# A change to a kernel

A Trainium2 kernel in Tile. Each change is traced through the code before it is run; then its result is given, and at the end why.

## The inputs

From the reference program:

~~~python
D_MODEL = 1024
BATCH = 1
SEQ = 1024
DEPTH = 2
GRID_W = 64
CTX_LEN = 256
N_MIXERS = 2
RET_HEADS = 4
RET_QK_DIM = D_MODEL // RET_HEADS
RET_V_DIM = 2 * D_MODEL // RET_HEADS
RET_CHUNK = 128
DECAY_EXP_FWD = 5.0
DECAY_EXP_BWD = 5.5
ROPE_BASE = 10000.0
CONV_WIDTH = 3
FFN_HIDDEN = -(-8 * D_MODEL // (3 * 256)) * 256
N_RET_LAYERS = (DEPTH + N_MIXERS - 1) // N_MIXERS
N_CONV_LAYERS = DEPTH // N_MIXERS
EPS = 1e-6
kernel_name = "hybrid_retention_shortconv_dit"
_drawn_inputs = setup_inputs
def setup_inputs(seed: int = 0) -> dict:
    key = jax.random.key(seed)
    ks = jax.random.split(key, 20)
    D, F = D_MODEL, FFN_HIDDEN
    nrm = jax.random.normal
    f32 = jnp.float32
    return {
        "x": nrm(ks[0], (BATCH, SEQ, D), f32),
        "c": nrm(ks[1], (BATCH, D), f32),
        "ctx": nrm(ks[2], (BATCH, CTX_LEN, D), f32),
        "c_ctx": nrm(ks[3], (D,), f32),
        "ada_w": nrm(ks[4], (DEPTH, D, 6 * D), f32) * (0.5 * D ** -0.5),
        "ada_b": nrm(ks[5], (DEPTH, 6 * D), f32) * 0.02,
        "norm_mix": 1.0 + 0.02 * nrm(ks[6], (DEPTH, D), f32),
        "norm_ffn": 1.0 + 0.02 * nrm(ks[7], (DEPTH, D), f32),
        "ret_w_qkvg": nrm(ks[8], (N_RET_LAYERS, D, 6 * D), f32) * D ** -0.5,
        "ret_w_o": nrm(ks[9], (N_RET_LAYERS, 2 * D, D), f32) * (2 * D) ** -0.5,
        "conv_w_in": nrm(ks[10], (N_CONV_LAYERS, D, 3 * D), f32) * D ** -0.5,
        "conv_w": nrm(ks[11], (N_CONV_LAYERS, CONV_WIDTH, D), f32) * CONV_WIDTH ** -0.5,
        "conv_w_out": nrm(ks[12], (N_CONV_LAYERS, D, D), f32) * D ** -0.5,
        "ffn_w1": nrm(ks[13], (DEPTH, D, F), f32) * D ** -0.5,
        "ffn_w3": nrm(ks[14], (DEPTH, D, F), f32) * D ** -0.5,
        "ffn_w2": nrm(ks[15], (DEPTH, F, D), f32) * F ** -0.5,
        "final_norm": 1.0 + 0.02 * nrm(ks[16], (D,), f32),
    }
def setup_inputs(seed=0):
    import zlib
    import numpy as np
    out = dict(_drawn_inputs(seed))
    spreads = {}
    factors = {'norm_mix': 3.885, 'norm_ffn': 6.457, 'final_norm': 2.85}
    for name, (base, spread) in spreads.items():
        noise = np.random.default_rng([zlib.crc32(name.encode()), seed]).standard_normal(out[name].shape)
        drawn = base * np.exp(spread * noise) if base else spread * noise
        out[name] = __import__('jax').numpy.asarray(drawn.astype(out[name].dtype))
    for name, factor in factors.items():
        out[name] = (out[name] * factor).astype(out[name].dtype)
    return out
~~~

## The kernel

This version passes the check below.

~~~python
from collections import deque
from contextlib import ExitStack
import numpy as np
import concourse.bass as bass
import concourse.tile as tile
from concourse import mybir
from concourse._compat import with_exitstack
from concourse.masks import make_identity
F32 = mybir.dt.float32
F32R = mybir.dt.float32r
I32 = mybir.dt.int32
AF = mybir.ActivationFunctionType
ALU = mybir.AluOpType
P = 128
D = 1024
T = 1024
CTX = 256
TB = 512
NTB = T // TB
KT = D // P
HEADS = 4
DK = 256
DV = 512
NCH = T // P
NCX = CTX // P
FH = 2816
FT = FH // P
EPS = 1e-6
R_O = ((0, 6), (6, 6), (12, 4))
R_F = ((0, 6), (6, 6), (12, 6), (18, 4))
R_C = ((0, 4), (4, 4))
C_ADAB = 0
C_NMIX = 96
C_NFFN = 112
C_FIN = 128
C_CONV = 136
N_COLS = 160
N_UNITS = 38
N_EXTRA = 6
N_TILES = 13
@with_exitstack
def hybrid_kernel(ctx: ExitStack, tc: tile.TileContext, a: dict):
    nc = tc.nc
    const = ctx.enter_context(tc.tile_pool(name="const", bufs=1))
    up = ctx.enter_context(tc.tile_pool(name="up", bufs=N_UNITS))
    tp = ctx.enter_context(tc.tile_pool(name="tp", bufs=N_TILES))
    sm = ctx.enter_context(tc.tile_pool(name="sm", bufs=4))
    dr = ctx.enter_context(tc.tile_pool(name="dr", bufs=1, space=bass.MemoryType.DRAM))
    pp = ctx.enter_context(
        tc.tile_pool(name="pp", bufs=8, space=bass.MemoryType.PSUM, reuse_waits="tile")
    )
    def unit():
        return up.tile([P, 2, 512], F32R, tag="u", name="u")
    def raw():
        return up.tile([P, 1024], F32, tag="u", name="raw")
    def ttile():
        return tp.tile([P, 512], F32, tag="t", name="tt")
    first_phase = ExitStack()
    extra = {"e": first_phase.enter_context(tc.tile_pool(name="ep", bufs=N_EXTRA))}
    def raw2():
        return extra["e"].tile([P, 1024], F32, tag="e", name="raw2")
    def next_phase():
        first_phase.close()
        extra["l"] = ctx.enter_context(tc.tile_pool(name="lp", bufs=2 * N_EXTRA))
    def ttile2():
        return extra["l"].tile([P, 512], F32, tag="l", name="t2")
    def bank():
        return pp.tile([P, 512], F32, tag="p", name="ps")
    cols = const.tile([P, N_COLS], F32, name="cols")
    nc.sync.dma_start(cols, a["cols"])
    cc = const.tile([P, KT, 2], F32, name="cc")
    nc.sync.dma_start(cc, a["cc"])
    sc = const.tile([P, KT, 2], F32, name="sc")
    nc.scalar.activation(sc, cc, AF.Silu)
    ident = const.tile([P, P], F32, name="ident")
    make_identity(nc, ident)
    ones = const.tile([P, P], F32, name="ones")
    nc.vector.memset(ones, 1.0)
    hooks = deque()
    def unit_done(n=1):
        for _ in range(n):
            if hooks:
                hooks.popleft()()
    def flush():
        while hooks:
            hooks.popleft()()
    def nothing():
        pass
    def split(dst_hi, dst_lo, src, eng=None):
        nc.scalar.copy(dst_hi, src)
        (eng or nc.vector).tensor_sub(dst_lo, src, dst_hi.bitcast(F32))
    def mm3(ps, w_hi, w_lo, x_hi, x_lo, first, last, group=True):
        kw = {} if group else {"skip_group_check": True}
        nc.tensor.matmul(ps, w_hi, x_lo, start=first, stop=False, **kw)
        nc.tensor.matmul(ps, w_lo, x_hi, start=False, stop=False, **kw)
        nc.tensor.matmul(ps, w_hi, x_hi, start=False, stop=last, **kw)
    def rsqrt(dst, v, n):
        s = sm.tile([P, 8], I32, tag="rs_i", name="rs_i")
        nc.vector.tensor_scalar(
            s[:, :n], v.bitcast(I32), 1, None, op0=ALU.logical_shift_right
        )
        nc.vector.tensor_scalar(
            dst.bitcast(I32), s[:, :n], -1, 1597463007, op0=ALU.mult, op1=ALU.add
        )
        for _ in range(3):
            u = sm.tile([P, 8], F32, tag="rs_u", name="rs_u")
            nc.vector.tensor_tensor(u[:, :n], dst, dst, op=ALU.mult)
            nc.vector.scalar_tensor_tensor(
                u[:, :n], u[:, :n], -0.5, v, op0=ALU.mult, op1=ALU.mult
            )
            nc.vector.scalar_tensor_tensor(
                dst, u[:, :n], 1.5, dst, op0=ALU.add, op1=ALU.mult
            )
    def to_scale(s, gain):
        nc.vector.scalar_tensor_tensor(s, s, 1.0, gain, op0=ALU.add, op1=ALU.mult)
    def ada_raw(i, b):
        out = []
        for half in range(2):
            r = raw()
            nc.sync.dma_start(r, a["ada_w"][i, b, :, half * 1024 : (half + 1) * 1024])
            out += [r[:, k * 256 : (k + 1) * 256] for k in range(4)]
        return out
    mods = {
        (i, n): const.tile([P, KT], F32, name=f"ada_{i}_{n}")
        for i, n in ((0, 2), (0, 4), (0, 3), (0, 5), (1, 1), (1, 0), (1, 2), (1, 4), (1, 3), (1, 5))
    }
    gains = {(0, 4): C_NFFN, (1, 1): C_NMIX + 8, (1, 4): C_NFFN + 8}
    todo = deque((i, n, b) for i, n in mods for b in range(4))
    def ada_next():
        if not todo:
            return
        i, n, b = todo.popleft()
        r = ada_raw(i, n * 4 + b)
        box = []
        def rows(k0, k1):
            if k0 == 0:
                box.append(ttile()[:, :256])
                nc.vector.tensor_scalar(box[0], r[0], sc[:, 0, 0:1], None, op0=ALU.mult)
            for kt in range(max(k0, 1), k1):
                nc.vector.scalar_tensor_tensor(
                    box[0], r[kt], sc[:, kt, 0:1], box[0], op0=ALU.mult, op1=ALU.add
                )
        def over_partitions():
            ps = bank()
            for j in range(2):
                nc.tensor.matmul(
                    ps[:, j : j + 1], box[0][:, j * P : (j + 1) * P], ones[:, 0:1],
                    start=True, stop=True,
                )
            o = C_ADAB + i * 48 + n * 8 + b * 2
            out = mods[i, n][:, b * 2 : b * 2 + 2]
            nc.vector.tensor_tensor(out, ps[:, :2], cols[:, o : o + 2], op=ALU.add)
            if (i, n) in gains:
                to_scale(out, cols[:, gains[i, n] + b * 2 : gains[i, n] + b * 2 + 2])
        hooks.extend([nothing] + [lambda k=k: rows(k, k + 2) for k in range(0, KT, 2)])
        hooks.extend([nothing, over_partitions])
    def urgent(work):
        hooks.extendleft(reversed(work))
    def ada_both(i, chunk, mid=nothing):
        cps = bank()
        for half in range(2):
            ps = bank()
            for e in range(2):
                r = ada_raw(i, chunk * 4 + half * 2 + e)
                for kt in range(KT):
                    nc.tensor.matmul(
                        ps[:2, e * 256 : (e + 1) * 256], sc[:, kt], r[kt],
                        start=kt == 0, stop=kt == KT - 1,
                    )
            row = ttile()
            nc.scalar.copy(row[:2], ps[:2])
            if half == 0:
                mid()
            for n in range(4):
                c = half * 4 + n
                nc.tensor.transpose(
                    cps[:, 2 * c : 2 * c + 2], row[:2, n * P : (n + 1) * P], ident[:2, :2]
                )
        out = const.tile([P, KT, 2], F32, name=f"adab_{i}_{chunk}")
        o = C_ADAB + i * 48 + chunk * 8
        nc.vector.tensor_tensor(
            out, cps[:, : 2 * KT].rearrange("p (k v) -> p k v", v=2),
            cols[:, o : o + 8].unsqueeze(2).to_broadcast([P, KT, 2]), op=ALU.add,
        )
        return out
    def sq_add(acc, h, first, n=512, eng=nc.vector):
        if first:
            nc.scalar.activation(acc[:, :n], h, AF.Square)
        else:
            s = ttile()
            nc.scalar.activation(s[:, :n], h, AF.Square)
            eng.tensor_tensor(acc[:, :n], acc[:, :n], s[:, :n], op=ALU.add)
    def rstd_diag(acc, n):
        nb = n // P
        ps = bank()
        for j in range(nb):
            nc.tensor.matmul(
                ps[:, j : j + 1], acc[:, j * P : (j + 1) * P], ones[:, 0:1],
                start=True, stop=True,
            )
        v = sm.tile([P, 8], F32, tag="rs_v", name="rs_v")
        nc.vector.tensor_scalar(
            v[:, :nb], ps[:, :nb], 1.0 / D, EPS, op0=ALU.mult, op1=ALU.add
        )
        y = sm.tile([P, 8], F32, tag="rs_y", name="rs_y")
        rsqrt(y[:, :nb], v[:, :nb], nb)
        dg = ttile()
        for j in range(nb):
            nc.vector.tensor_scalar(
                dg[:, j * P : (j + 1) * P], ident, y[:, j : j + 1], None, op0=ALU.mult
            )
        return dg
    def spread(dg, n):
        rb = bank()
        nc.tensor.matmul(rb[:, :n], ones, dg[:, :n], start=True, stop=True)
        return rb
    def modulated(dst_hi, dst_lo, h, s, sh, rb, n, eng=None):
        nc.vector.scalar_tensor_tensor(
            h, h, s, rb[:, :n], op0=ALU.mult, op1=ALU.mult
        )
        if eng is None:
            nc.scalar.activation(dst_hi, h, AF.Identity, bias=sh)
            nc.vector.scalar_tensor_tensor(
                dst_lo, h, sh, dst_hi.bitcast(F32), op0=ALU.add, op1=ALU.subtract
            )
        else:
            nc.scalar.activation(h, h, AF.Identity, bias=sh)
            split(dst_hi, dst_lo, h, eng)
    def load_raw(src, nk, alloc=raw):
        out = []
        for j in range(2):
            r = alloc()
            nc.sync.dma_start(r[:, : nk * P], src[:, j * nk * P : (j + 1) * nk * P])
            out.append(r)
        return out
    def load_pair(src, nk, other=()):
        raws = load_raw(src, nk)
        out = {}
        u, used = None, 4
        for j in range(2):
            kt = 0
            while kt < nk:
                if used == 4:
                    u, used = unit(), 0
                n = min(4 - used, nk - kt)
                s = slice(used * P, (used + n) * P)
                split(
                    u[:, 0, s], u[:, 1, s], raws[j][:, kt * P : (kt + n) * P],
                    nc.gpsimd if len(out) // 4 in other else nc.vector,
                )
                for k in range(n):
                    c = slice((used + k) * P, (used + k + 1) * P)
                    out[kt + k, j] = (u[:, 0, c], u[:, 1, c])
                used += n
                kt += n
        return out
    def product(xs, w, nk, tb, j):
        ps = bank()
        for kt in range(nk):
            x = xs[kt, tb]
            mm3(ps, *w[kt, j], x[:, 0], x[:, 1], kt == 0, kt == nk - 1)
        return ps
    def linear(xs, nk, blocks, tokens_first=False, between=None, pops=1):
        def one(w, tb, consume):
            for j in range(2):
                consume(j, tb, product(xs, w, nk, tb, j), False)
                unit_done(pops)
        ws = {}
        def weights(n):
            if n < len(blocks) and n not in ws:
                src = blocks[n][0]
                ws[n] = src if isinstance(src, dict) else load_pair(src, nk)
        weights(0)
        if tokens_first:
            for tb in range(NTB):
                for n, (_, consume, *_) in enumerate(blocks):
                    weights(n + 1)
                    one(ws[n], tb, consume)
                if between is not None:
                    between(tb)
        else:
            for n, (_, consume, *_) in enumerate(blocks):
                weights(n + 1)
                for tb in range(NTB):
                    one(ws[n], tb, consume)
    def from_dram(xs, src, k0, n, tbs=range(NTB)):
        for tb in tbs:
            for k in range(n):
                if (k, tb) not in xs:
                    t = ttile()
                    nc.sync.dma_start(t, src(k0 + k, tb))
                    x = unit()
                    split(x[:, 0], x[:, 1], t)
                    xs[k, tb] = x
    S_X = {4: "21-11", 5: "22", 2: "11", 3: "12-22", 1: "11+22", 6: "11+12", 7: "21+22"}
    S_W = {4: "22", 5: "11+12", 2: "21+22", 3: "11", 1: "11+22", 6: "21-11", 7: "12-22"}
    S_ORDER = (4, 5, 2, 3, 1, 6, 7)
    S_AHEAD = 4
    def combined(parts, name, eng):
        if len(name) == 2:
            return parts[name]
        t = ttile()
        op = ALU.add if name[2] == "+" else ALU.subtract
        eng.tensor_tensor(t, parts[name[:2]], parts[name[3:]], op=op)
        return t
    def s_operand(xs, b, n, kt):
        name = S_X[n]
        parts = {f"{i + 1}{j + 1}": (kt + 4 * i, j) for i in range(2) for j in range(2)}
        if name in parts and parts[name] in xs:
            return xs[parts[name]]
        t = combined(
            {k: b[v] for k, v in parts.items()}, name, nc.gpsimd if kt % 2 else nc.vector
        )
        u = unit()
        split(u[:, 0], u[:, 1], t)
        return u
    def strassen(xc, blocks, tail, alloc=raw):
        seq = [(p, n) for p in range(len(blocks)) for n in S_ORDER]
        raws, ws = {}, {}
        def load(p):
            if p < len(blocks) and p not in raws:
                r = load_raw(blocks[p][0], KT, alloc)
                raws[p] = {
                    f"{j + 1}{i + 1}": r[j][:, i * 512 : (i + 1) * 512]
                    for i in range(2) for j in range(2)
                }
        def weight(i):
            if i < len(seq):
                p, n = seq[i]
                t = combined(raws[p], S_W[n], nc.vector)
                u = unit()
                split(u[:, 0], u[:, 1], t)
                ws[i] = u
        ahead = [lambda: load(0)] + [lambda i=i: weight(i) for i in range(S_AHEAD)]
        return ahead, lambda: strassen_products(xc, blocks, tail, seq, ws, load, weight)
    def strassen_products(xc, blocks, tail, seq, ws, load, weight):
        banks, m = {}, {}
        for i, (p, n) in enumerate(seq):
            consume = blocks[p][1]
            if n == S_ORDER[0]:
                load(p + 1)
                blocks[p][2]()
            if i == len(seq) - tail[0]:
                tail[1]()
            while i not in ws:
                hooks.popleft()()
            weight(i + S_AHEAD)
            first = {4: "v", 5: "z", 1: "x", 6: "y"}.get(n)
            where = first or {2: "v", 3: "z", 7: "x"}[n]
            if first:
                banks[where] = bank()
            ps, w = banks[where], ws.pop(i)
            for kt in range(4):
                c = slice(kt * P, (kt + 1) * P)
                x = xc[n][kt]
                mm3(
                    ps, w[:, 0, c], w[:, 1, c], x[:, 0], x[:, 1],
                    first is not None and kt == 0, kt == 3, False,
                )
            if n in (4, 5, 1):
                m[n] = ttile()
                nc.scalar.copy(m[n], ps)
            if n == 2:
                consume(1, 0, ps, False)
            if n == 3:
                consume(0, 1, ps, False)
                nc.vector.tensor_sub(m[4], m[4], m[5])
                nc.vector.tensor_add(m[5], m[4], ps)
                nc.vector.tensor_sub(m[5], m[5], banks["v"])
            if n == 1:
                nc.vector.tensor_add(m[5], m[5], m[1])
            if n == 6:
                nc.vector.tensor_add(m[5], m[5], ps)
                consume(1, 1, m[5], True)
            if n == 7:
                nc.vector.tensor_add(m[4], m[4], ps)
                consume(0, 0, m[4], True)
            unit_done()
    def spilled(name, *counts, shape=(P, 512)):
        if not counts:
            return dr.tile(list(shape), F32, name=name)
        return [spilled(f"{name}_{i}", *counts[1:], shape=shape) for i in range(counts[0])]
    q_d = spilled("q_d", HEADS, 2, NTB)
    k_d = spilled("k_d", HEADS, (NCH + NCX) // 2)
    v_d = spilled("v_d", HEADS, NCH + NCX)
    g_d = spilled("g_d", HEADS, NCH)
    s_d = spilled("s_d", HEADS, NTB)
    og_d = spilled("og_d", HEADS, NTB, shape=(P, 4, 512))
    u_d = spilled("u_d", FT, NTB)
    h_d = spilled("h_d", KT, NTB)
    def piece(src):
        out = []
        for e in range(2):
            r = raw2()
            nc.sync.dma_start(r, src[:, e * 1024 : (e + 1) * 1024])
            out += [r[:, :512], r[:, 512:]]
        return out
    def in_parts(src):
        u = unit()
        split(u[:, 0], u[:, 1], src)
        return u
    ct = [ttile() for _ in range(KT // 2)]
    for t, src in zip(ct, a["cxT"]):
        nc.scalar.dma_start(t, src)
    ch = [ct[kt // 2][:, (kt % 2) * CTX : (kt % 2 + 1) * CTX] for kt in range(KT)]
    acc = ttile()
    for kt, h in enumerate(ch):
        sq_add(acc, h, kt == 0, CTX)
    box = {}
    s1 = ada_both(0, 1, lambda: box.update(dg=rstd_diag(acc, CTX)))
    to_scale(s1, cols[:, C_NMIX : C_NMIX + 8].unsqueeze(2).to_broadcast([P, KT, 2]))
    ctx_blocks = [a["w_kc"][0, j] for j in range(2)]
    ctx_blocks += [a["w_v"][h // 2, h % 2] for h in range(HEADS)]
    c_raws, c_ws = {}, {}
    def ctx_load(n):
        if n < 2 * len(ctx_blocks):
            c_raws[n] = piece(ctx_blocks[n // 2][n % 2])
    def ctx_weight(b, kt):
        if b < len(ctx_blocks):
            c_ws[b, kt] = in_parts(c_raws[2 * b + kt // 4][kt % 4])
    def middle():
        rb = spread(box["dg"], CTX)
        for kt, h in enumerate(ch):
            nc.vector.scalar_tensor_tensor(
                h, h, s1[:, kt, 1:2], rb[:, :CTX], op0=ALU.mult, op1=ALU.mult
            )
        ctx_load(0)
        ctx_load(1)
        for kt in range(4):
            ctx_weight(0, kt)
    sh1 = ada_both(0, 0, middle)
    ac = {}
    for kt, h in enumerate(ch):
        if kt % 2 == 0:
            x = unit()
        ac[kt] = x[:, :, (kt % 2) * CTX : (kt % 2 + 1) * CTX]
        sh = sh1[:, kt, 1:2]
        nc.scalar.activation(ac[kt][:, 0], h, AF.Identity, bias=sh)
        nc.vector.scalar_tensor_tensor(
            ac[kt][:, 1], h, sh, ac[kt][:, 0].bitcast(F32), op0=ALU.add, op1=ALU.subtract
        )
    xr = [raw() for _ in range(KT)]
    xt = {(kt, tb): xr[kt][:, tb * TB : (tb + 1) * TB] for kt in range(KT) for tb in range(NTB)}
    xc = {n: {} for n in S_ORDER}
    def load_x(tb):
        for kt in range(KT):
            nc.sync.dma_start(xt[kt, tb], a["xT"][kt, tb])
    def x_hooks(tb):
        box = {}
        def sq(k2):
            if k2 == 0:
                box["acc"] = ttile()
            for kt in (2 * k2, 2 * k2 + 1):
                sq_add(box["acc"], xt[kt, tb], kt == 0, TB, nc.gpsimd)
        def diag():
            box["dg"] = rstd_diag(box["acc"], TB)
        def mod(k2):
            if k2 == 0:
                box["rb"] = spread(box["dg"], TB)
            for kt in (2 * k2, 2 * k2 + 1):
                h = xt[kt, tb]
                nc.vector.scalar_tensor_tensor(
                    h, h, s1[:, kt, 0:1], box["rb"], op0=ALU.mult, op1=ALU.mult
                )
                nc.scalar.activation(h, h, AF.Identity, bias=sh1[:, kt, 0:1])
        out = [lambda k2=k2: sq(k2) for k2 in range(4)] + [diag]
        return out + [lambda k2=k2: mod(k2) for k2 in range(4)]
    def x_operand(n, kt):
        xc[n][kt] = s_operand({}, xt, n, kt)
    def operand_hooks(n):
        return [lambda kt=kt: x_operand(n, kt) for kt in range(4)]
    kdec = const.tile([P, HEADS, NCH + NCX, 2], F32, name="kdec")
    nc.scalar.dma_start(kdec, a["kdec"])
    odec = const.tile([P, HEADS, 2], F32, name="odec")
    nc.scalar.dma_start(odec, a["odec"])
    lg = [
        [float(np.float32(np.log1p(-np.exp2(-e - h)))) for e in (5.0, 5.5)]
        for h in range(HEADS)
    ]
    steps = NCX + NCH
    vs, qh, kh, sh, st, s_hl, part, loaded, gates = {}, {}, {}, {}, {}, {}, {}, {}, {}
    ss = [sm.tile([P, NCH], F32, name=f"ss{h}", bufs=1) for h in range(HEADS)]
    ys = [sm.tile([P, NCH], F32, name=f"ys{h}", bufs=1) for h in range(HEADS)]
    def chunk(n, d):
        return NCH + n if n < NCX else (n - NCX if d == 0 else NCH + NCX - 1 - n)
    def get(key, src):
        if key not in loaded:
            t = ttile()
            nc.sync.dma_start(t, src)
            loaded[key] = t
    def load_update(h, n, d):
        c = chunk(n, d)
        get(("k", h, c // 2, d), k_d[h][c // 2])
        get(("v", h, c), v_d[h][c])
    def load_read(h, n, d):
        c = chunk(n, d)
        for m in range(2):
            get(("q", h, c // 4, m), q_d[h][m][c // 4])
        if d == 0:
            get(("s", h, c // 4), s_d[h][c // 4])
            get(("v", h, c), v_d[h][c])
    def value(h, c):
        if (h, c) not in vs:
            v = loaded["v", h, c]
            t = unit()
            nc.scalar.copy(t[:, 0], v)
            nc.gpsimd.tensor_sub(t[:, 1], v, t[:, 0].bitcast(F32))
            vs[h, c] = t
    def prepare_update(h, n, d):
        c = chunk(n, d)
        k = loaded["k", h, c // 2, d][:, (c % 2) * DK : (c % 2 + 1) * DK]
        kd = kdec[:, h, c, d : d + 1]
        t = tp.tile([P, 2, DK], F32R, tag="t", name="kh")
        nc.scalar.activation(t[:, 0], k, AF.Copy, scale=kd)
        nc.vector.scalar_tensor_tensor(
            t[:, 1], k, kd, t[:, 0].bitcast(F32), op0=ALU.mult, op1=ALU.subtract
        )
        kh[h, n, d] = t
        value(h, c)
    def prepare_read(h, n, d):
        if d == 0:
            value(h, chunk(n, d))
    def prepare_queries(h, n, d):
        c = chunk(n, d)
        if (h, c // 4) not in qh:
            qh[h, c // 4] = []
            for m in range(2):
                t = unit()
                split(t[:, 0], t[:, 1], loaded["q", h, c // 4, m])
                qh[h, c // 4].append(t)
        if d == 0 and (h, c // 4) not in sh:
            t = unit()
            split(t[:, 0], t[:, 1], loaded["s", h, c // 4])
            sh[h, c // 4] = t
    def update(h, n, d):
        c = chunk(n, d)
        if n == 0:
            st[d] = [bank(), bank()]
        v, k = vs[h, c], kh[h, n, d]
        for m in range(2):
            mm3(
                st[d][m], k[:, 0, m * P : (m + 1) * P], k[:, 1, m * P : (m + 1) * P],
                v[:, 0], v[:, 1], n == 0, True, n == 0,
            )
        if n >= NCX - 1:
            f = float(np.exp((n - NCX + 1) * P * lg[h][d]))
            s_hl[d] = []
            for m in range(2):
                s = unit()
                nc.scalar.activation(s[:, 0], st[d][m], AF.Copy, scale=f)
                nc.vector.scalar_tensor_tensor(
                    s[:, 1], st[d][m], f, s[:, 0].bitcast(F32),
                    op0=ALU.mult, op1=ALU.subtract,
                )
                s_hl[d].append(s)
    def read(h, n, d):
        c = chunk(n, d)
        q = qh[h, c // 4]
        t0 = slice((c % 4) * P, (c % 4 + 1) * P)
        ops = bank()
        for m in range(2):
            mm3(
                ops, q[m][:, 0, t0], q[m][:, 1, t0],
                s_hl[d][m][:, 0], s_hl[d][m][:, 1], m == 0, m == 1 and d == 1,
            )
        if d == 0:
            v, s = vs[h, c], sh[h, c // 4]
            mm3(ops, s[:, 0, t0], s[:, 1, t0], v[:, 0], v[:, 1], False, True)
        od = odec[:, h, d : d + 1]
        if (h, c) not in part:
            ob = ttile2()
            nc.scalar.activation(ob, ops, AF.Copy, scale=od)
            part[h, c] = ob
            return
        o = part[h, c]
        nc.vector.scalar_tensor_tensor(o, ops, od, o, op0=ALU.mult, op1=ALU.add)
        sq = ttile()
        nc.scalar.activation(sq, o, AF.Square, accum_out=ss[h][:, c : c + 1])
    def rms(h):
        vv = sm.tile([P, 8], F32, tag="rs_v", name="rs_v")
        nc.vector.tensor_scalar(vv, ss[h], 1.0 / DV, EPS, op0=ALU.mult, op1=ALU.add)
        rsqrt(ys[h], vv, NCH)
    def gate(h, c):
        if c < NCH:
            gt = ttile()
            nc.sync.dma_start(gt, g_d[h][c])
            gates[h, c] = gt
    def finish(h, c):
        gt = gates[h, c]
        nc.vector.scalar_tensor_tensor(
            gt, part[h, c], ys[h][:, c : c + 1], gt, op0=ALU.mult, op1=ALU.mult
        )
        ot = bank()
        for b in range(4):
            nc.tensor.transpose(ot[:, b * P : (b + 1) * P], gt[:, b * P : (b + 1) * P], ident)
        og = ttile()
        nc.scalar.copy(og, ot)
        t0 = (c % 4) * P
        nc.scalar.dma_start(
            og_d[h][c // 4][:, :, t0 : t0 + P], og.rearrange("p (b t) -> p b t", b=4)
        )
        gate(h, c + 2)
    def og_of(k, tb):
        return og_d[k // 4][tb][:, k % 4]
    seq = [(None, (0, 0))]
    for h in range(HEADS):
        for n in range(1, steps):
            nxt = (h, n) if n < steps - 1 else ((h + 1, 0) if h + 1 < HEADS else None)
            seq.append(((h, n) if n >= NCX else None, nxt))
    def ahead(i, on_read, on_update, d):
        if i < len(seq):
            if seq[i][0] is not None:
                on_read(*seq[i][0], d)
            if seq[i][1] is not None:
                on_update(*seq[i][1], d)
    def start():
        for i in range(3):
            for d in range(2):
                ahead(i, load_read, load_update, d)
        for d in range(2):
            ahead(0, prepare_read, prepare_update, d)
    def no_update(h, n, d):
        pass
    def ctx_out(b, t, ps):
        out = ttile()
        nc.scalar.copy(out, ps)
        if b >= 2:
            nc.scalar.dma_start(v_d[b - 2][NCH + t], out)
            return
        for e in range(2):
            nc.scalar.dma_start(
                k_d[2 * b + e][NCH // 2][:, t * DK : (t + 1) * DK], out[:, e * DK : (e + 1) * DK]
            )
    def ctx_layer(tail):
        load_x(0)
        ctx_load(2)
        load_x(1)
        for kt in range(4, KT):
            ctx_weight(0, kt)
        for b in range(len(ctx_blocks)):
            ps = [bank() for _ in range(NCX)]
            if b == len(ctx_blocks) - 1:
                urgent(tail)
            for kt in range(KT):
                if kt % 4 == 0:
                    ctx_load(2 * b + 3 + kt // 4)
                ctx_weight(b + 1, kt)
                w = c_ws.pop((b, kt))
                for t in range(NCX):
                    x = ac[kt][:, :, t * P : (t + 1) * P]
                    mm3(ps[t], x[:, 0], x[:, 1], w[:, 0], w[:, 1], kt == 0, kt == KT - 1)
                if kt % 2 == 1:
                    unit_done(2 if b > 1 and kt % 4 == 1 else 1)
            for t in range(NCX):
                ctx_out(b, t, ps[t])
    T_ORDER = (4, 2, 6, 3, 5, 1, 7)
    T_PIECE = {4: "22", 2: "21", 6: "11", 5: "12"}
    def by_tokens(blocks):
        seq = [(p, n) for p in range(len(blocks)) for n in T_ORDER]
        raws, ws = {}, {}
        def load(i):
            if i < len(seq) and seq[i][1] in T_PIECE:
                p, n = seq[i]
                name = T_PIECE[n]
                raws[p, name] = piece(blocks[p][0][int(name[0]) - 1, int(name[1]) - 1])
        def weight(i, kt):
            if i < len(seq):
                p, n = seq[i]
                parts = {k: r[kt] for (b, k), r in raws.items() if b == p}
                ws[i, kt] = in_parts(combined(parts, S_W[n], nc.vector))
        def loads():
            load(0)
            load(1)
        ahead = [loads] + [lambda kt=kt: weight(0, kt) for kt in range(4)]
        return ahead, lambda at={}: by_tokens_products(blocks, seq, ws, load, weight, at)
    def by_tokens_products(blocks, seq, ws, load, weight, at):
        banks, pa, pb = {}, {}, {}
        for i, (p, n) in enumerate(seq):
            if i in at:
                at[i]()
            load(i + 2)
            while len(xc[n]) < 4 or len(ws) < 4:
                hooks.popleft()()
            consume = blocks[p][1]
            w = [ws.pop((i, kt)) for kt in range(4)]
            for t in range(4):
                weight(i + 1, t)
                own = n in (4, 6, 3, 1)
                if own:
                    banks[t] = bank()
                ps = banks[t]
                for kt in range(4):
                    x = xc[n][kt][:, :, t * P : (t + 1) * P]
                    mm3(
                        ps, x[:, 0], x[:, 1], w[kt][:, 0], w[kt][:, 1],
                        own and kt == 0, kt == 3, False,
                    )
                if n == 4:
                    pa[t] = ttile()
                    nc.scalar.copy(pa[t], ps)
                if n == 2:
                    consume(1, t, ps, False)
                    pb[t] = ttile()
                    nc.vector.tensor_sub(pb[t], pa[t], ps)
                if n in (6, 3, 1):
                    nc.vector.tensor_add(pb[t], pb[t], ps)
                if n in (3, 7):
                    nc.vector.tensor_add(pa[t], pa[t], ps)
                if n == 5:
                    consume(0, 4 + t, ps, False)
                    nc.vector.tensor_sub(pa[t], pa[t], ps)
                if n == 1:
                    consume(1, 4 + t, pb[t], True)
                if n == 7:
                    consume(0, t, pa[t], True)
                unit_done()
            blocks[p][2](n)
    def turned(h, c0, k2):
        ps = bank()
        for e in range(2):
            for m in range(2):
                o = e * DK + m * P
                nc.tensor.transpose(ps[:, o : o + P], k2[m][:, e * P : (e + 1) * P], ident)
        t = ttile()
        nc.scalar.copy(t, ps)
        nc.scalar.dma_start(k_d[h][c0 // 2], t)
    def scores(h, tb, qs, ks):
        ps = bank()
        for c in range(4):
            o = c * P
            for m in range(2):
                nc.tensor.matmul(
                    ps[:, o : o + P], ks[m][:, o : o + P], qs[m][:, o : o + P],
                    start=m == 0, stop=m == 1,
                )
        t = ttile()
        nc.vector.tensor_tensor(
            t.rearrange("p (c i) -> p c i", c=4), ps.rearrange("p (c i) -> p c i", c=4),
            mask[:, h].unsqueeze(1).to_broadcast([P, 4, P]), op=ALU.mult,
        )
        nc.scalar.dma_start(s_d[h][tb], t)
    rope = {}
    def load_rope():
        rope["t"] = [raw(), raw()]
        for e in range(2):
            nc.scalar.dma_start(rope["t"][e], a["rope"][:, e])
        mask_t = ttile()
        nc.scalar.dma_start(mask_t, a["mask"])
        rope["mask"] = mask_t.rearrange("p (h i) -> p h i", h=HEADS)
    def rotary(alloc, done):
        early = {}
        def consume(j, tb, ps, own):
            cos, sin = (r[:, tb * TB : (tb + 1) * TB] for r in rope["t"])
            if not own:
                early[tb] = ttile(), ttile()
                for t, f in zip(early[tb], (cos, sin)):
                    nc.vector.tensor_tensor(t, ps, f, op=ALU.mult)
                return
            c, s = early.pop(tb)
            t = ttile()
            nc.gpsimd.tensor_tensor(t, ps, sin if j else cos, op=ALU.mult)
            nc.gpsimd.tensor_tensor(ps, ps, cos if j else sin, op=ALU.mult)
            r = alloc()
            out = [r[:, :TB], r[:, TB:]]
            if j:
                nc.vector.tensor_sub(out[0], c, t)
                nc.vector.tensor_add(out[1], s, ps)
            else:
                nc.vector.tensor_sub(out[0], t, s)
                nc.vector.tensor_add(out[1], ps, c)
            done(tb, out)
        return consume
    def head_blocks(h):
        qs = {}
        def queries(tb, out):
            qs[tb] = out
            for m in range(2):
                nc.scalar.dma_start(q_d[h][m][tb], out[m])
        def keys(tb, ks):
            hooks.append(nothing)
            hooks.append(lambda: scores(h, tb, qs[tb], ks))
            for e in range(2):
                part = [k[:, e * 2 * P : (e + 1) * 2 * P] for k in ks]
                hooks.append(lambda e=e, part=part: turned(h, tb * 4 + e * 2, part))
        return [
            (a["w_q"][h], rotary(raw2, queries), nothing),
            (a["w_k"][h], rotary(raw, keys), nothing),
        ]
    def valued(p):
        def consume(j, c, ps, own):
            t = ps
            if not own:
                t = ttile()
                nc.scalar.copy(t, ps)
            nc.scalar.dma_start(v_d[2 * p + j][c], t)
        return consume
    def gated(p):
        def consume(j, c, ps, own):
            t = ps if own else ttile()
            nc.scalar.activation(t, ps, AF.Silu)
            nc.scalar.dma_start(g_d[2 * p + j][c], t)
        return consume
    def between(n):
        if n in (4, 6, 5, 7):
            ada_next()
    for tb in range(NTB):
        hooks.extend(x_hooks(tb))
        for n in ((4, 2), (6, 3, 5, 1, 7))[tb]:
            hooks.extend(operand_hooks(n))
    v_ahead, v_products = by_tokens(
        [(a["w_v"][p], valued(p), between if p else lambda n: None) for p in range(2)]
    )
    qk_ahead, qk_products = strassen(
        xc, [x for h in range(HEADS) for x in head_blocks(h)], (S_AHEAD, lambda: urgent(g_ahead)), raw2
    )
    g_ahead, g_products = by_tokens([(a["w_g"][p], gated(p), between) for p in range(2)])
    last = 2 * len(T_ORDER) - 1
    def close():
        flush()
        next_phase()
        start()
    ctx_layer(v_ahead)
    v_products({last - 1: load_rope, last: lambda: urgent(qk_ahead)})
    mask = rope["mask"]
    qk_products()
    rope.clear()
    g_products({last: close})
    flush()
    xs_first = {}
    for i, (r, _) in enumerate(seq):
        for d in range(2):
            ahead(i, read, update, d)
            ahead(i + 1, prepare_read, prepare_update, d)
            ahead(i + 2, prepare_queries, no_update, d)
            ahead(i + 3, load_read, load_update, d)
            unit_done()
            if i == len(seq) - 3 + d:
                from_dram(xs_first, og_of, 0, 3 + 3 * d, (0,))
        if r is not None and r[1] == steps - 1:
            h = r[0]
            rms(h)
            for c in range(2):
                gate(h, c)
            hooks.append(nothing)
            hooks.extend(lambda h=h, c=c: finish(h, c) for c in range(NCH))
    n_first = R_O[0][1]
    w_first = load_pair(a["w_o"][:, : n_first * 256], n_first)
    from_dram(xs_first, og_of, 0, n_first)
    first = {}
    for n in range(4):
        first[n // 2, n % 2] = product(xs_first, w_first, n_first, n // 2, n % 2)
        unit_done(3 if n == 0 else 2)
    flush()
    H = {}
    def out_proj(src, ranges, w, gate, consume, residual, keep=True, pre=None, early=None):
        accs = [ttile() for _ in range(NTB)]
        o = 0
        for r, (k0, n) in enumerate(ranges):
            final = r == len(ranges) - 1
            blocks = []
            for pr in range(4):
                def add(j, tb, ps, _, pr=pr, r=r, final=final):
                    kt = pr * 2 + j
                    if j == 0 and tb == 0 and not final:
                        ada_next()
                    if r == 0:
                        H[kt, tb] = ttile2() if kt < N_EXTRA else ttile()
                        nc.sync.dma_start(H[kt, tb], residual(kt, tb))
                    h = H[kt, tb]
                    nc.vector.scalar_tensor_tensor(
                        h, ps, gate[:, kt : kt + 1], h, op0=ALU.mult, op1=ALU.add
                    )
                    if final:
                        sq_add(accs[tb], h, kt == 0)
                        if keep:
                            nc.scalar.dma_start(h_d[kt][tb], h)
                blocks.append([w[:, o : o + n * 256], add])
                o += n * 256
            if r == 0 and pre is not None:
                xs, ready = pre
                for (tb, j), ps in ready.items():
                    blocks[0][1](j, tb, ps, False)
                blocks.pop(0)
            else:
                xs = early if r == 0 and early is not None else {}
                blocks[0][0] = load_pair(blocks[0][0], n)
                from_dram(xs, src, k0, n)
            def between(tb):
                flush()
                box = []
                def diag():
                    box.append(rstd_diag(accs[tb], TB))
                def tiles():
                    consume(tb, spread(box[0], TB))
                hooks.extend([diag] + [nothing] * (1 - tb) + [tiles])
            linear(xs, n, blocks, final, between if final else None, 1 if final else 2)
    def h_of(kt, tb):
        return h_d[kt][tb]
    def u_of(k, tb):
        return u_d[k][tb]
    def modulator(xs, s, sh):
        def consume(tb, rb):
            for kt in range(KT):
                x = unit()
                modulated(
                    x[:, 0], x[:, 1], H[kt, tb], s[:, kt : kt + 1], sh[:, kt : kt + 1], rb, TB,
                    nc.gpsimd if kt % 3 == 1 else nc.vector,
                )
                xs[kt, tb] = x
        return consume
    def up_layer(xs, blocks, n_plain, tail):
        tiles = dict(H)
        xc = {}
        def operand(n):
            xc[n] = [s_operand(xs, tiles, n, kt) for kt in range(4)]
        hooks.extend(lambda n=n: operand(n) for n in (4, 3, 1, 6))
        linear(xs, KT, blocks[:n_plain], True)
        flush()
        for n in (5, 2, 7):
            operand(n)
        ahead, products = strassen(xc, blocks[n_plain:], (7, lambda: hooks.extend(tail)))
        for f in ahead:
            f()
        products()
        flush()
    def ffn(i, xs, consume, keep):
        sv = {}
        def pair(pr):
            def act(j, tb, ps, own):
                t = ps if own else ttile()
                nc.scalar.activation(t, ps, AF.Silu)
                sv[pr, j, tb] = t
            def mul(j, tb, ps, own):
                t = sv.pop((pr, j, tb))
                nc.vector.tensor_tensor(t, t, ps, op=ALU.mult)
                nc.scalar.dma_start(u_d[pr * 2 + j][tb], t)
            return [(a["w1"][i, pr], act, ada_next if pr % 2 else nothing), (a["w3"][i, pr], mul, nothing)]
        early = {}
        n = R_F[0][1]
        tail = [
            lambda: from_dram(early, u_of, 0, 4, (0,)),
            lambda: from_dram(early, u_of, 0, n, (0,)),
            lambda: from_dram(early, u_of, 0, n),
        ]
        up_layer(xs, [x for pr in range(FT // 2) for x in pair(pr)], 2, tail)
        out_proj(u_of, R_F, a[f"w2_{i}"], mods[i, 5], consume, h_of, keep, early=early)
    fx = {}
    out_proj(
        og_of, R_O, a["w_o"], mods[0, 2], modulator(fx, mods[0, 4], mods[0, 3]),
        lambda kt, tb: a["xT"][kt, tb], pre=(xs_first, first),
    )
    xs = {}
    ffn(0, fx, modulator(xs, mods[1, 1], mods[1, 0]), True)
    def conv_tap(k, ft):
        o = C_CONV + k * 8 + ft
        return cols[:, o : o + 1]
    cx = {}
    def conv_blocks(pr):
        def gates_c(j, tb, ps, own):
            t = ps
            if not own:
                t = ttile()
                nc.scalar.copy(t, ps)
            cx[pr, j, tb] = t
        def gated_x(j, tb, ps, own):
            t = cx[pr, j, tb]
            nc.vector.tensor_tensor(t, t, ps, op=ALU.mult)
        def conv(j, tb, ps, own):
            ft = pr * 2 + j
            y = ttile()
            x, other = cx[pr, j, tb], cx[pr, j, 1 - tb]
            nc.scalar.activation(y, x, AF.Copy, scale=conv_tap(1, ft))
            pieces = [(0, y[:, 1:], x[:, : TB - 1]), (2, y[:, : TB - 1], x[:, 1:])]
            if tb == 0:
                pieces.append((2, y[:, TB - 1 :], other[:, :1]))
            else:
                pieces.append((0, y[:, :1], other[:, TB - 1 :]))
            for k, dst, src in pieces:
                nc.vector.scalar_tensor_tensor(
                    dst, src, conv_tap(k, ft), dst, op0=ALU.mult, op1=ALU.add
                )
            nc.vector.tensor_tensor(y, y, ps, op=ALU.mult)
            nc.scalar.dma_start(u_d[ft][tb], y)
        return [
            (a["w_ci"][1, pr], gates_c, nothing), (a["w_ci"][2, pr], gated_x, nothing),
            (a["w_ci"][0, pr], conv, nothing),
        ]
    early = {}
    n = R_C[0][1]
    tail = [
        lambda: from_dram(early, u_of, 0, n, (0,)),
        lambda: from_dram(early, u_of, 0, n),
    ]
    up_layer(xs, [x for pr in range(4) for x in conv_blocks(pr)], 2, tail)
    fx = {}
    out_proj(
        u_of, R_C, a["w_co"], mods[1, 2], modulator(fx, mods[1, 4], mods[1, 3]), h_of, early=early
    )
    def result(tb, rb):
        for kt in range(KT):
            t = ttile()
            nc.vector.scalar_tensor_tensor(
                t, H[kt, tb], cols[:, C_FIN + kt : C_FIN + kt + 1], rb,
                op0=ALU.mult, op1=ALU.mult,
            )
            nc.sync.dma_start(a["outT"][kt * P : (kt + 1) * P, tb * TB : (tb + 1) * TB], t)
    ffn(1, fx, result, False)
    flush()
def _constants():
    tok = np.arange(T)
    n = DK // 4
    freqs = (10000.0 ** (-np.arange(n) / n)).astype(np.float32)
    ang = np.concatenate(
        [pos.astype(np.float32)[None] * freqs[:, None] for pos in (tok // 64, tok % 64)]
    ).astype(np.float64)
    rope = np.stack([np.cos(ang), np.sin(ang)], axis=1)
    h = np.arange(HEADS)
    lf = np.log1p(-np.exp2(-5.0 - h)).astype(np.float32).astype(np.float64)
    lb = np.log1p(-np.exp2(-5.5 - h)).astype(np.float32).astype(np.float64)
    scale = DK**-0.5
    p = np.arange(P)
    kdec = np.zeros((P, HEADS, NCH + NCX, 2), np.float64)
    for c in range(NCH):
        i = (c * P + p)[:, None]
        kdec[:, :, c, 0] = np.exp(-(i + 1) * lf) * scale
        kdec[:, :, c, 1] = np.exp((i - T) * lb) * scale
    for c in range(NCX):
        i = (c * P + p)[:, None]
        kdec[:, :, NCH + c, 0] = np.exp((CTX - 1 - i) * lf) * scale
        kdec[:, :, NCH + c, 1] = np.exp(i * lb) * scale
    odec = np.stack([np.exp((p[:, None] + 1) * lf), np.exp((P - p[:, None]) * lb)], axis=2)
    j, i = p[:, None, None], p[None, None, :]
    both = np.where(j < i, 1.0, np.where(j == i, 2.0, np.exp((j - i) * (lf + lb)[None, :, None])))
    mask = both * np.exp(-(j + 1) * lf[None, :, None]) * scale
    return {
        "rope": rope.astype(np.float32),
        "kdec": kdec.astype(np.float32),
        "odec": odec.astype(np.float32),
        "mask": mask.astype(np.float32).reshape(P, -1),
    }
def _blocks(w, nk):
    return w.reshape(nk, P, -1, 2, P).transpose(2, 1, 3, 0, 4).reshape(-1, P, nk * 256)
def _col(v):
    return v.reshape(-1, KT, P).transpose(2, 0, 1).reshape(P, -1)
def _layout(i):
    w = i["ret_w_qkvg"][0]
    perm = np.arange(DK).reshape(2, 2, DK // 4).transpose(1, 0, 2).reshape(-1)
    wq = [w[:, h * DK : (h + 1) * DK][:, perm] for h in range(HEADS)]
    wk = [w[:, D + h * DK : D + (h + 1) * DK][:, perm] for h in range(HEADS)]
    def pieces(x):
        x = x.reshape(2, 4, P, -1, 2, 512).transpose(3, 4, 0, 2, 1, 5)
        return x.reshape(-1, 2, 2, P, 2048)
    def rows(w2, ranges):
        return np.concatenate(
            [
                _blocks(w2[k0 * P : (k0 + n) * P], n).transpose(1, 0, 2).reshape(P, -1)
                for k0, n in ranges
            ], axis=1,
        )
    arrays = {
        "xT": i["x"][0].reshape(NTB, TB, KT, P).transpose(2, 0, 3, 1),
        "cxT": i["ctx"][0].reshape(CTX, KT // 2, 2, P).transpose(1, 3, 2, 0)
        .reshape(KT // 2, P, 2 * CTX),
        "cc": np.stack([_col(i["c"][0]), _col(i["c_ctx"])], axis=2),
        "cols": np.concatenate(
            [_col(i["ada_b"]), _col(i["norm_mix"]), _col(i["norm_ffn"]), _col(i["final_norm"]),
             _col(i["conv_w"][0])], axis=1,
        ),
        "ada_w": np.stack(
            [x.reshape(KT, P, -1, 256).transpose(2, 1, 0, 3).reshape(-1, P, KT * 256)
             for x in i["ada_w"]]
        ),
        "w_q": np.concatenate([_blocks(x, KT) for x in wq]),
        "w_k": np.concatenate([_blocks(x, KT) for x in wk]),
        "w_kc": pieces(np.concatenate(wk, axis=1)),
        "w_v": pieces(w[:, 2 * D : 4 * D]),
        "w_g": pieces(w[:, 4 * D :]),
        "w_o": rows(i["ret_w_o"][0], R_O),
        "w1": np.stack([_blocks(x, KT) for x in i["ffn_w1"]]),
        "w3": np.stack([_blocks(x, KT) for x in i["ffn_w3"]]),
        "w2_0": rows(i["ffn_w2"][0], R_F),
        "w2_1": rows(i["ffn_w2"][1], R_F),
        "w_ci": _blocks(i["conv_w_in"][0], KT).reshape(3, 4, P, KT * 256),
        "w_co": rows(i["conv_w_out"][0], R_C),
    }
    arrays.update(_constants())
    return {k: np.ascontiguousarray(v) for k, v in arrays.items()}
def kernel(**inputs):
    import concourse.bacc as bacc
    from concourse.bass_utils import run_bass_kernel_spmd
    given = _layout({k: np.asarray(v) for k, v in inputs.items()})
    nc = bacc.Bacc("TRN2", target_bir_lowering=False, num_devices=1)
    arrays, aps = {}, {}
    for name, v in given.items():
        arrays[f"in_{name}"] = v
        aps[name] = nc.dram_tensor(
            f"in_{name}", v.shape, mybir.dt.from_np(v.dtype), kind="ExternalInput"
        ).ap()
    aps["outT"] = nc.dram_tensor("out_T", (D, T), F32, kind="ExternalOutput").ap()
    with tile.TileContext(nc) as tc:
        hybrid_kernel(tc, aps)
    r = run_bass_kernel_spmd(nc, [arrays], core_ids=[0])
    return np.ascontiguousarray(r.results[0]["out_T"].T)[None]
~~~

## The check

Each version is built for the chip and then run in the instruction-level simulator with its race detector on. The run must end, and the outputs must be finite and agree with the reference within bounds. A version can fail by a data race, a semaphore race, a deadlock, NaN or inf, wrong values, a read of memory that it has not written, or a refusal by the build. The simulator fills memory that was never written with NaN and refuses most reads of bytes that still belong to an earlier tile. Tile gives a tile its slot at its first write; tiles of one tag take their slots in the order in which the code first writes them, while other ready work may be reordered; a deadlock over slots is found when the kernel is built. The race detector takes semaphore waits and drains, with what follows from them, as order. Queue order serves between TensorE's matmuls and transposes, except in the row-tile case below; on another engine it does not order a compute instruction's write after an earlier compute instruction's read, whatever the distance. It also counts as data races, when nothing orders them, two engines on one PSUM bank and 32-partition quadrant, reads included; two matmuls from different row tiles of one tiling mode into one bank and quadrant; and two Pool instructions in which different Q7 cores both read or both write the same 16 partitions, the cores being counted from each operand's start partition. A wait on an engine's compute instruction covers its earlier compute instructions. Most reads of SBUF or PSUM bytes last written under another tensor's name are refused, padding included.

## Change 1, to the kernel above

~~~diff
--- before.py
+++ after.py
@@ -463,8 +463,10 @@
                     h, h, s1[:, kt, 0:1], box["rb"], op0=ALU.mult, op1=ALU.mult
                 )
                 nc.scalar.activation(h, h, AF.Identity, bias=sh1[:, kt, 0:1])
-        out = [lambda k2=k2: sq(k2) for k2 in range(4)] + [diag]
-        return out + [lambda k2=k2: mod(k2) for k2 in range(4)]
+        return (
+            [lambda k2=k2: sq(k2) for k2 in range(4)],
+            [nothing, diag, nothing] + [lambda k2=k2: mod(k2) for k2 in range(4)],
+        )
     def x_operand(n, kt):
         xc[n][kt] = s_operand({}, xt, n, kt)
     def operand_hooks(n):
@@ -760,15 +762,17 @@
             t = ttile()
             nc.gpsimd.tensor_tensor(t, ps, sin if j else cos, op=ALU.mult)
             nc.gpsimd.tensor_tensor(ps, ps, cos if j else sin, op=ALU.mult)
-            r = alloc()
-            out = [r[:, :TB], r[:, TB:]]
-            if j:
-                nc.vector.tensor_sub(out[0], c, t)
-                nc.vector.tensor_add(out[1], s, ps)
-            else:
-                nc.vector.tensor_sub(out[0], t, s)
-                nc.vector.tensor_add(out[1], ps, c)
-            done(tb, out)
+            def sums():
+                r = alloc()
+                out = [r[:, :TB], r[:, TB:]]
+                if j:
+                    nc.vector.tensor_sub(out[0], c, t)
+                    nc.vector.tensor_add(out[1], s, ps)
+                else:
+                    nc.vector.tensor_sub(out[0], t, s)
+                    nc.vector.tensor_add(out[1], ps, c)
+                done(tb, out)
+            urgent([nothing, sums])
         return consume
     def head_blocks(h):
         qs = {}
@@ -777,11 +781,10 @@
             for m in range(2):
                 nc.scalar.dma_start(q_d[h][m][tb], out[m])
         def keys(tb, ks):
-            hooks.append(nothing)
-            hooks.append(lambda: scores(h, tb, qs[tb], ks))
-            for e in range(2):
-                part = [k[:, e * 2 * P : (e + 1) * 2 * P] for k in ks]
-                hooks.append(lambda e=e, part=part: turned(h, tb * 4 + e * 2, part))
+            def both():
+                for e in range(2):
+                    turned(h, tb * 4 + e * 2, [k[:, e * 2 * P : (e + 1) * 2 * P] for k in ks])
+            hooks.extend([lambda: scores(h, tb, qs[tb], ks), both])
         return [
             (a["w_q"][h], rotary(raw2, queries), nothing),
             (a["w_k"][h], rotary(raw, keys), nothing),
@@ -803,10 +806,13 @@
     def between(n):
         if n in (4, 6, 5, 7):
             ada_next()
-    for tb in range(NTB):
-        hooks.extend(x_hooks(tb))
-        for n in ((4, 2), (6, 3, 5, 1, 7))[tb]:
-            hooks.extend(operand_hooks(n))
+    (sq0, mod0), (sq1, mod1) = x_hooks(0), x_hooks(1)
+    hooks.extend(sq0 + mod0)
+    for f, g in zip(sq1, operand_hooks(4)):
+        hooks.extend([f, g])
+    hooks.extend(operand_hooks(2) + mod1)
+    for n in T_ORDER[2:]:
+        hooks.extend(operand_hooks(n))
     v_ahead, v_products = by_tokens(
         [(a["w_v"][p], valued(p), between if p else lambda n: None) for p in range(2)]
     )
@@ -816,7 +822,6 @@
     g_ahead, g_products = by_tokens([(a["w_g"][p], gated(p), between) for p in range(2)])
     last = 2 * len(T_ORDER) - 1
     def close():
-        flush()
         next_phase()
         start()
     ctx_layer(v_ahead)
@@ -825,7 +830,6 @@
     qk_products()
     rope.clear()
     g_products({last: close})
-    flush()
     xs_first = {}
     for i, (r, _) in enumerate(seq):
         for d in range(2):
~~~

### Trace

1. Hunks in order:
   - `x_hooks` returns two lists (4 `sq` hooks; `nothing, diag, nothing` and 4 `mod` hooks).
   - `rotary` defers the two vector sums and `done` through `urgent([nothing, sums])`. Tags touched: `t`, `e` (queries), `u` (keys).
   - `keys` queues `scores` and one `both` instead of four hooks.
   - The x hooks are reordered: sq0, mod0, sq1 interleaved with operand 4, operand 2, mod1, then 6,3,5,1,7.
   - `flush()` is gone from `close`, and also after `g_products`.

2. Does an operand read x before modulation? `S_X[4]="21-11"` maps to (kt+4,0) and (kt,0), and `S_X[2]="11"` to (kt,0). Both are tb 0 and follow all of mod0. Operands 6,3,5,1,7 follow mod1. `sq1` reads (kt,1) before mod1 overwrites it, as it must. Each `x_hooks` call has its own `box`. Closed.

3. Do operands arrive in time? The list holds 11+8+4+7+20 = 50 hooks. `ctx_layer` pops 4+4+4·6 = 32, five of them `v_ahead`, which leaves 23. Trip i=0 of v pops three mods and 6_0; i=1 pops 6_1..6_3 and 3_0; the pattern holds until i=5 pops 7_1..7_3. n=6 at i=2 finds four operands, and n=7 at i=6 does too. `u` count at i=5, t=3: 28 operands + 8 weights = 36 of 38. At i=4, t=3: 24 operands, 4–5 of xr and 8 weights stay within 38. The tb 1 `rb` bank sits beside four product banks, 5 of 8.

4. Do the deferred sums read intact data? `c, s = early.pop(tb)`, `t` and `ps` are bound per call. `ps` is m[5] or m[4], an SBUF `ttile`, legal for Pool. The next block assigns new tiles to `m[4]`/`m[5]`. cos and sin are read before deferral, so `rope.clear()` cannot hurt; `mask` is bound separately. Index 5 pops `nothing`; index 6 puts two more in front and pops `nothing`; the next block pops sums for tb 0, then tb 1.

5. Is `qs[tb]` set before `scores`? Query sums run at k-block indices 0 and 1. Key sums, which queue scores, run a block later. Set.

6. Tag `e`, 6 slots. Backlog entering qk is w3, then 3 and 7 ada hooks. Block 0 spends five pops on it (6 left), block 1 three (3 left), block 2 three (0 left). Head 0's scores therefore wait until block 3. At block 3 index 0, live are: query outputs of head 0 (2), load 3 (2), load 4 (2). Head 1's query sum needs a seventh. Deadlock? Load 3 is last read by `weight` for index 6, issued at block 3 index 2, which needs no `e` slot and may be scheduled past the blocked sum. `S_W[7]="12-22"` reads both raws, so both slots come free.

7. Does that weight have its own `t` and `u` slots while the sums are stuck? `t`: two sums hold 4 each = 8, mask 1, m4, m5, the weight's temporary 1: 12 of 13. The ada box ended at block 2 index 4. `u`: 28 operands, 2 rope, 2 keys, 5 weights: 37 of 38. It proceeds; the sum follows.

8. Other `u` peaks. Block 0: 28+2 rope+3 ada+5 = 38. Block 2 index 1: second ada raw 1, keys 2, rope 2, weights 5, 28: 38; the raw goes when its last rows are popped at index 2, and index 2's weight replaces a released one. Block 4 index 1: `both` of head 0 tb 1 still pending, so one old key tile and two new: 28+2+3+5 = 38. Exact, not over.

9. Later blocks: in block 5 the second query sum again waits for load 5 or scores of tb 1, with only 4 sum tiles held in `t`; load 5's last weight is at index 2. Block 7 index 3 loads g pieces: 4 plus 2 queries = 6, since load 7 was last read at index 2. The g i=0 `load(2)` needs two more, freed by scores at t=0 and t=2 of the same trip; piece "11" is wanted only at i=1. The while loop there pops ksum0, ksum1, w1, w2, w3 from a non-empty deque, so no IndexError.

10. First `flush` removed: what is pending at `close`? After g i=0 the deque holds no scores or `both` (four pops take s0, b0, s1, b1), so every k_d and s_d write is traced before `start()` reads them, and q_d too. Only ada hooks remain: after i=11 eight, i=12 leaves r4, r6, nothing, over. None uses `ep`; `load(15)` and later weights do not exist, so closing `ep` catches no later access.

11. `t` around `start()`: its loads are 13 tiles and then 2 `kh`. With 4 `pa` and the ada box held, some wait. i=13 allocates no `t` (n=7 adds into `pa`, `gated` works in place), rows and `over_partitions` need none, and v8 is released by `value` alone. All can run past the waiting loads.

12. Second `flush` removed: `between(7)` leaves 7 ada hooks for the retention loop. The box is first written at i=0, d=1. Live `t` then: k0, k3, v0, v7, two kh, v1, v6, box = 9; at i=1 about 11, at i=2 11 with old kh counted. `over_partitions` runs at i=3, taking one bank beside four state banks and transient reads. Head 0's `finish` hooks come at i=9, later. `mods[0,3]` is needed only after the later `flush()` before `out_proj`. Complete.

13. Forecast: nothing found fails. The riskiest access is head 1's query sum taking a seventh `e` tile; it is closed by `weight(i + S_AHEAD)` at block 3 index 2 releasing load 3 with 12 of 13 `t` and 37 of 38 `u` slots used. The remaining doubt is the exact 38-slot fits. The version is expected to pass.

Verdict before the run: it passes the check (chance of passing: 85 in 100).

### Result

The version passed the check.

## Why change 1 passed

A near version deadlocked:

~~~text
DeadlockException: Deadlock detected!
Tile raw2_3821 (needed by I-3822, InstDMACopy from kernel.py::395) is waiting for a slot of tag 'e' of pool 'ep' (bufs=6); all of that tag's slots are held by raw2_3416, raw2_3745, raw2_3770, raw2_3815, raw2_3817, raw2_3819.
If the tiles on a line above must be live at the same time, raise bufs= for their tag or give some of them another tag.
  line 1105, in kernel: with tile.TileContext(nc) as tc:
~~~

From that version to this one:

~~~diff
--- before.py
+++ after.py
@@ -782,9 +782,8 @@
                 nc.scalar.dma_start(q_d[h][m][tb], out[m])
         def keys(tb, ks):
-            hooks.append(nothing)
-            hooks.append(lambda: scores(h, tb, qs[tb], ks))
-            for e in range(2):
-                part = [k[:, e * 2 * P : (e + 1) * 2 * P] for k in ks]
-                hooks.append(lambda e=e, part=part: turned(h, tb * 4 + e * 2, part))
+            def both():
+                for e in range(2):
+                    turned(h, tb * 4 + e * 2, [k[:, e * 2 * P : (e + 1) * 2 * P] for k in ks])
+            hooks.extend([lambda: scores(h, tb, qs[tb], ks), both])
         return [
             (a["w_q"][h], rotary(raw2, queries), nothing),
~~~

The deciding place is tag `e`, six slots, when `urgent(g_ahead)` issues `loads` at index 3 of the last q/k block and `piece` takes four tiles. A query tile stays live until its `scores` matmul.

Each head gets 14 pops from `unit_done`. The deferred sums add 8 hooks. `hooks.extend([lambda: scores(h, tb, qs[tb], ks), both])` adds 4 more, so 12 fit in 14, and every score before head 3 has been issued: 2 query tiles + 4 piece tiles = 6.

The near version queues four hooks per `keys` call, 16 per head against 14. Eleven hooks are then waiting at `loads`, with five query tiles live (one of head 1, two each of heads 2 and 3).

The message fits: raw2_3815, 3817, 3819 and the refused 3821 are the four piece tiles, and raw2_3416, 3745, 3770 are likely head 2's second and head 3's two query tiles. Likely the cycle closes because `weight(1, 2)` needs 3821 and blocks later `t` tiles, so PSUM banks are not drained and 3416's score gets none. The deciding rule, slots granted in code order, is the check's; no program exists for a chip.

The trace in hindsight. Step 9 decided it: "4 plus 2 queries = 6" at the g pieces is the count that the near version breaks. Step 10's finding that `scores` and `both` are all issued after the first g product completes it. Recounted, the hook backlogs 11, 6, 3, 0 and the 12 of 13 `t` slots hold. Step 13 ranks head 1's query sum as riskiest; that wait clears through load 3, while the near version's message points to the g pieces. The pass settles the doubt over the exact 38-slot `u` fits of step 8 and the waiting loads of step 11, for this build.

To carry over. When work is deferred into a hook queue drained at a fixed rate, compare hooks added with pops per period, then count the tiles that undrained hooks keep live at the next burst of allocations from their tag.
